# A change to a kernel

A Trainium2 kernel in raw Bass. Each change is traced through the code before it is run; then its result is given, and at the end why.

## The inputs

From the reference program:

~~~python
D_MODEL = 1024
BATCH = 1
SEQ = 256
DEPTH = 2
HEAD_DIM = 64
MIX_WIDTH = D_MODEL
N_HEADS_A = (MIX_WIDTH // 2) // (2 * HEAD_DIM)
DV_A = 2 * HEAD_DIM
N_HEADS_B = (MIX_WIDTH // 2) // HEAD_DIM
DILATED_PATTERNS = ((128, 1), (512, 4), (2048, 16))
N_HEADS_C = (MIX_WIDTH // 2) // HEAD_DIM
MOBA_BLOCK = 256
MOBA_TOPK = 3
MOBA_Q_CHUNK = 16
N_HEADS_D = (MIX_WIDTH // 2) // HEAD_DIM
FORGET_BIAS_INIT = 4.0
Q_BLOCK = 128
NUM_BUCKETS = 32
MAX_DISTANCE = 128
N_BIAS_HEADS = max(N_HEADS_A + N_HEADS_B, N_HEADS_C)
D_FF = -(-8 * D_MODEL // (3 * 256)) * 256
LN_EPS = 1e-5
DEEPNORM_ALPHA = (2 * DEPTH) ** 0.25
DEEPNORM_BETA = (8 * DEPTH) ** -0.25
ATTN_SCALE = HEAD_DIM ** -0.5
AB_SIZES = [N_HEADS_A * 2 * HEAD_DIM, N_HEADS_A * 2 * HEAD_DIM, N_HEADS_A * DV_A,
            N_HEADS_B * HEAD_DIM, N_HEADS_B * HEAD_DIM, N_HEADS_B * HEAD_DIM]
CD_SIZES = [N_HEADS_C * HEAD_DIM] * 3 + [N_HEADS_D * HEAD_DIM] * 3 + [N_HEADS_D]
IN_AB = sum(AB_SIZES)
TOP_K = 2
def setup_inputs(seed=0):
    out = dict(first_inputs(seed))
    for name, value in second_inputs(seed + 1).items():
        if name != "x":
            out[name + "_2"] = value
    return out
def setup_inputs(seed=0):
    import zlib
    import numpy as np
    out = dict(_drawn_inputs(seed))
    spreads = {}
    factors = {'diff_subln_g': 27.407,
     'conv_ln_b_2': 5.718,
     'lru_b_r_2': 8.0,
     'lru_b_i_2': 8.0,
     'b_group_2': 10.112,
     'b_expert_2': 13.875,
     'g_ple_2': 6.911,
     'conv_dw_b_2': 3.276}
    for name, (base, spread) in spreads.items():
        noise = np.random.default_rng([zlib.crc32(name.encode()), seed]).standard_normal(out[name].shape)
        drawn = base * np.exp(spread * noise) if base else spread * noise
        out[name] = jnp.asarray(drawn.astype(out[name].dtype))
    for name, factor in factors.items():
        out[name] = (out[name] * factor).astype(out[name].dtype)
    return out
~~~

## The kernel

This version passes the check below. Parts that the changes do not touch are left out, as marked.

~~~python
import math
from contextlib import ExitStack
import numpy as np
import concourse.bass as bass
from concourse import mybir
# ... lines 6 to 11 stand in the diff
T = 256
TT = T // P
D = 1024
KT = D // P
DEPTH = 2
DH = 64
D_FF = 2816
FT = D_FF // P
# ... lines 20 to 27 left out
CT = 4
# ... lines 29 to 32 left out
RING = 4
UNIT = 2048
ARING = 2
# ... lines 36 to 39 left out
VEC_AT = {}
_at = 0
for _name, _n in VECS:
    VEC_AT[_name] = _at
    _at += _n
N_VEC = _at
# ... lines 46 to 49 left out
UNIT_AT = {}
_at = 0
for _name, _n in STAGES:
    UNIT_AT[_name] = _at
    _at += _n
N_UNITS = _at
BANK_AT = {"v0": 0, "qk0": 4, "fi0": 12, "v1": 34, "qk1": 38, "fi1": 46, "z": 68}
NORMS = [("heads", 4), ("ln0", 8), ("ln1", 8), ("ln2", 8), ("ln3", 8), ("mix", 8), ("ple_proj", 8),
         ("conv", 4), ("ffn", 8), ("gate", 8), ("final", 8)]
SQ_AT = {}
# ... lines 60 to 65 left out
STAGED = 8
ADA_PIECES = 48
# ... lines 68 to 90 left out
            "head_rows": rows, "flip": np.ascontiguousarray(ident[::-1])}
# ... lines 92 to 98 stand in the diff
        wring = sb("wring", [P, RING, UNIT])
        aring = sb("aring", [P, ARING, UNIT])
        w13 = sb("w13", [P, 4, 4096])
        arena = sb("arena", [P, 8192])
# ... lines 103 to 108 left out
        vec = sb("vec", [P, N_VEC])
# ... lines 110 to 113 left out
        w_forget = sb("w_forget", [P, KT, 8])
        ada = sb("ada", [P, DEPTH, 48])
        ada_raw = sb("ada_raw", [P, 4])
        drv = sb("drv", [P, 4, 5, 8])
        mins = sb("mins", [P, MAPS, 2])
        den = sb("den", [P, MAPS, 2])
        small = sb("small", [P, 64])
# ... lines 121 to 124 left out
        qk = arena[:, 0:4096].rearrange("p (n t) -> p n t", t=T)
        val = arena[:, 4096:6144].rearrange("p (a n) -> p a n", a=TT)
        o = arena[:, 6144:8192].rearrange("p (n t) -> p n t", t=T)
        bias = arena2[:, 0:17 * 256].rearrange("p (n t) -> p n t", t=256)
# ... lines 129 to 131 left out
        gate_s = arena[:, FT * T:(FT + 2) * T].rearrange("p (n t) -> p n t", t=T)
# ... lines 133 to 144 left out
        cat = arena[:, 0:2048].rearrange("p (n t) -> p n t", t=T)
# ... lines 146 to 172 left out
        added_in, bias_rows = d_flat[0:16, 512:896], d_flat[0:16, 1536:1920]
# ... lines 174 to 180 stand in the diff
            return half(4 + n // 2, n % 2)
        consts_in = sem("consts_in")
        x_in = sem("x_in")
# ... lines 184 to 189 stand in the diff
        ada_done = sem("ada_done")
        silu_c = sem("silu_c")
        dve_seq, act_seq, pool_seq = sem("dve_seq"), sem("act_seq"), sem("pool_seq")
# ... lines 193 to 198 stand in the diff
        prob_ready, pt_mm, pt_copied, o_mm, o_copied = (sem(n) for n in (
            "prob_ready", "pt_mm", "pt_copied", "o_mm", "o_copied"))
        fd_mm, fd_in, fd_abs, fd_exp, fd_ready, fd_head = (sem(n) for n in (
            "fd_mm", "fd_in", "fd_abs", "fd_exp", "fd_ready", "fd_head"))
        head_std, o_ready = sem("head_std"), sem("o_ready")
        resid, centred, normed = sem("resid"), sem("centred"), sem("normed")
# ... lines 205 to 211 left out
        conv_done, dve_taps = sem("conv_done"), sem("dve_taps")
# ... lines 213 to 215 left out
        conv_norm, cat_ready = sem("conv_norm"), sem("cat_ready")
        xr_ready, gates_mm, gates_act, lru_l, lru_t, lru_u, gelu_a, gelu_b = (sem(n) for n in (
            "xr_ready", "gates_mm", "gates_act", "lru_l", "lru_t", "lru_u", "gelu_a", "gelu_b"))
# ... lines 219 to 237 left out
        def each_unit(eng, n, first, body, peel=0):
            for j in range(peel):
                body(j, None, j)
            whole = (n - peel) // RING
            if whole >= 2:
                with eng.Fori(0, whole) as i:
                    for k in range(RING):
                        body(peel + k, i, peel + k + i * RING)
                at = peel + whole * RING
            else:
                at = peel
            for j in range(at, n):
                body(j, None, j)
# ... lines 251 to 260 stand in the diff
                        ins = nce.scalar_tensor_tensor(conv[:, j, :], u_pad[:, j, t:t + T],
                                                       V("conv_w", j * CONV_W + t), conv[:, j, :], ALU.mult, ALU.add)
                    else:
                        ins = nce.tensor_scalar(conv[:, j, :], u_pad[:, j, 0:T], V("conv_w", j * CONV_W),
                                                V("conv_b", j), ALU.mult, ALU.add)
                    ins.then_inc(conv_done if t == CONV_W - 1 else taps, 1)
        block = ctx.enter_context(nc.Block())
        @block.sync
        def _(sp):
            def small_loads(loads, signal):
                for dst, src in loads:
                    sp.dma_start(dst, src).then_inc(signal, 16)
            small_loads(((table_in, a["table"]), (hot_in, a["hot"]), (added_in, a["added"]), (flip_in, a["flip"]),
# ... lines 274 to 280 stand in the diff
                    sp.dma_start(w13[:, 2 * which + s, :], a["w3" if which else "w1"][e2, s]).then_inc(
                        w13_loaded[which], 16)
            def load_w2(e2):
                for s in range(2):
                    sp.dma_start(arena[:, 4096 * s:4096 * (s + 1)], a["w2"][e2, s]).then_inc(w2_loaded, 16)
# ... lines 286 to 290 left out
            small_loads(((lam_in[:], a["lam_in"]), (bias[:, 16, :], a["causal"]), (w_forget[:], a["w_forget"]),
                         (w_route[:], a["w_route"]), (fsmall[0:8, 0:1], a["forget_b"]),
                         (fsmall[:, 1:9], a["head_rows"])), later_in)
# ... lines 294 to 311 stand in the diff
                load_w13(e2, 0)
                sp.wait_ge(up3, n)
                load_w13(e2, 1)
                sp.wait_ge(y1_mm, n)
# ... lines 316 to 328 left out
        def _(pool):
            seq = [0]
# ... lines 331 to 334 left out
            def ada_piece(k):
                if k >= STAGED + ARING:
                    pool.wait_ge(ada_done, k - ARING + 1)
                pool.dma_start(aring[:, k % ARING, :], a["ada"][k]).then_inc(a_loaded[k % ARING], 16)
            def pieces(lo, hi):
                for k in range(lo, hi):
# ... lines 341 to 349 stand in the diff
                    pool.wait_ge(normed, 8 * q + kt + 1)
                    nc.gpsimd.tensor_scalar(x[:, kt, :], d[:, kt, :], drv[:, q, 3, kt:kt + 1],
                                            drv[:, q, 4, kt:kt + 1], ALU.mult, ALU.add).then_inc(x_ready, 1)
# ... lines 353 to 361 stand in the diff
            link(nc.gpsimd.memset(cb[:], 0.0))
# ... lines 363 to 378 left out
        def _(pe):
            def unit(base, j, i):
                slot = (base + j) % RING
                pe.wait_ge(w_loaded[slot], (turn(j, i, base, RING) + 1) * 16)
                return slot
            def bank(stage, j, i):
                n = BANK_AT[stage] + j
# ... lines 386 to 440 stand in the diff
                base = SQ_AT[norm]
                for kt in range(n):
                    pe.wait_ge(sq_ready, base + kt + 1)
# ... lines 444 to 450 left out
            def attention(layer):
# ... lines 452 to 474 left out
                for i, (single, maps) in enumerate(items):
# ... lines 476 to 490 left out
                    if single:
                        hd = (maps[0] % 8) + 8 * (maps[0] // 8)
                        lo, width, at = hd * DH, DH, (hd % 2) * DH
                    else:
                        lo, width, at = i * P, P, 0
                    nc.tensor.matmul(psum[at:at + width, b, 0:T], val[:, 0, lo:lo + width], prob_t[:, i % 2, 0:T],
                                     start=True, stop=False)
                    nc.tensor.matmul(psum[at:at + width, b, P:T], val[:, 1, lo:lo + width], prob_t[:, i % 2, T:T + P],
                                     start=False, stop=True).then_inc(o_mm, 1)
# ... lines 500 to 513 stand in the diff
                    pe.wait_ge(bias_in, 16)
# ... lines 515 to 523 left out
                if layer == 0:
                    base = SQ_AT["heads"]
                    for i in range(4):
# ... lines 527 to 545 stand in the diff
                for kt in range(2):
                    last = nc.tensor.matmul(y_ps(n), wring[:, slot, kt * D + n * P:kt * D + (n + 1) * P],
                                            pt_in[:, kt, :], start=kt == 0, stop=kt == 1)
            last.then_inc(unit_done, 1)
# ... lines 550 to 570 left out
            for j in range(CT):
# ... lines 572 to 587 stand in the diff
            for b in range(4):
# ... lines 589 to 670 left out
            pe.wait_ge(sgt_c, n_all + 1)
# ... lines 672 to 678 stand in the diff
            act = act_e_
            seq = [0]
            f_act = ctx_act = None
            Id, Cp = ACT.Identity, ACT.Copy
            def A(out_ap, in_ap, func, **kw):
                return nc.scalar.activation(out_ap, in_ap, func, **kw)
# ... lines 685 to 697 left out
            act.dma_start(scratch, bias_rows).then_inc(bias_out, 16)
# ... lines 699 to 710 stand in the diff
                def exps(maps):
# ... lines 712 to 726 left out
            def layer_norm(q):
# ... lines 728 to 730 left out
                deviation(f"ln{q}", KT, D, eps_ln)
# ... lines 732 to 748 stand in the diff
                    act.wait_ge(later_in, LATER)
                    act.wait_ge(x_ready, 17)
                    A(f_x[0:8, :], psum[0:8, 3, 0:T], Id, bias=fsmall[0:8, 0:1]).then_inc(fd_in, 1)
# ... lines 752 to 760 left out
                if layer == 0:
                    for i in range(4):
                        act.wait_ge(o_copied, i + 1)
                        square("heads", i, o[:, i, :])
# ... lines 765 to 782 stand in the diff
            act.wait_ge(pad_zero, 2)
            for j in range(8):
                act.wait_ge(unit_done, UNIT_AT["z"] + j + 1)
                if j < 4:
                    if j >= 2:
                        act.wait_ge(bank_free, BANK_AT["z"] + j - 1)
                    A(gate_s[:, j % 2, :], half(j % 2, 1), ACT.Sigmoid).then_inc(gate_done, 1)
                else:
# ... lines 791 to 796 stand in the diff
# ... lines 797 to 800 left out
            for g in range(2):
                act.wait_ge(gates_mm, g + 1)
                for j in range(CT):
                    ins = A((g_r, g_i)[g][:, j, :], half(4 + 2 * g + j // 2, j % 2), ACT.Sigmoid,
                            bias=V("b_i" if g else "b_r", j))
# ... lines 806 to 817 left out
            deviation("conv", CT, 512, eps_rms)
# ... lines 819 to 824 stand in the diff
            deviation("ffn", KT, D, eps_rms)
# ... lines 826 to 865 left out
        def _(dve):
# ... lines 867 to 874 left out
            def ada_piece(k, slot, turn_, cols, bias_cols):
                if turn_ is None:
                    dve.wait_ge(staged_in[k], 16)
                else:
                    dve.wait_ge(a_loaded[slot], (turn_ + (1 - STAGED // ARING)) * 16)
                for t in range(2):
                    w = (staged(k) if turn_ is None else aring[:, slot, :])[:, t * D:(t + 1) * D]
                    v.tensor_tensor_reduce(out=w, in0=w, in1=cb[:], scale=1.0, scalar=0.0, op0=ALU.mult, op1=ALU.add,
                                           accum_out=ada_raw[:, 2 * slot + t:2 * slot + t + 1]).then_inc(ada_sum, 1)
                dve.wait_ge(ada_sum, k * 2 + 2)
                v.tensor_tensor(cols, ada_raw[:, 2 * slot:2 * slot + 2], bias_cols, ALU.add).then_inc(ada_done, 1)
            ada_cols = ada[:].rearrange("p l n -> p (l n)")
# ... lines 887 to 897 stand in the diff
                    link(stt(drv[:, q, 1, :], part(l, sc), 1.0, g, ALU.add, ALU.mult))
                    link(stt(drv[:, q, 2, :], part(l, sc), 1.0, b, ALU.add, ALU.mult))
                    link(v.tensor_tensor(drv[:, q, 2, :], drv[:, q, 2, :], part(l, sh), ALU.add))
                alpha = ALPHA if q < 3 else 1.0
                link(v.tensor_scalar(drv[:, q, 3, :], g, alpha, None, ALU.mult))
                v.tensor_scalar(drv[:, q, 4, :], b, alpha, None, ALU.mult).then_inc(drv_ready, 1)
                dve.wait_ge(drv_ready, q + 2)
# ... lines 905 to 919 left out
# ... lines 920 to 936 stand in the diff
# ... lines 937 to 942 left out
                def shift(maps):
# ... lines 944 to 976 left out
                def take_o(i, single, maps):
                    dve.wait_ge(o_mm, 12 * layer + i + 1)
                    tile, at, width = (maps[0] // 2, (maps[0] % 2) * DH, DH) if single else (i, 0, P)
# ... lines 980 to 994 left out
# ... lines 995 to 1005 stand in the diff
                    stt(d[:, kt, :], y_ps(kt), drv[:, q, 0, kt:kt + 1], x[:, kt, :], ALU.mult, ALU.add).then_inc(resid, 1)
                dve.wait_ge(mean_mm, q + 1)
                for kt in range(KT):
                    stt(d[:, kt, :], half(2, 0), -1.0 / D, d[:, kt, :], ALU.mult, ALU.add).then_inc(centred, 1)
# ... lines 1010 to 1021 stand in the diff
# ... lines 1022 to 1037 left out
                if layer == 0:
                    dve.wait_ge(std_ready, 1)
# ... lines 1040 to 1063 stand in the diff
            link(stt(small[:, 20:24], small[:, 40:44], 2.0, small[:, 20:24], ALU.mult, ALU.add))
            link(v.tensor_scalar(small[:, 20:24], small[:, 20:24], 8.0, None, ALU.mult))
            dve.wait_ge(pad_zero, 2)
# ... lines 1067 to 1074 stand in the diff
                    w = V("lru_w", j * LRU_W + t)
# ... lines 1076 to 1100 left out
            v.tensor_tensor(cat[:, CT:2 * CT, :], t_c, lru_g, ALU.mult).then_inc(lru_u, 5)
            dve.wait_ge(mean_mm, 5)
            for j in range(CT):
                stt(conv[:, j, :], half(2, 0), -1.0 / 512, conv[:, j, :], ALU.mult, ALU.add).then_inc(conv_norm, 1)
# ... lines 1105 to 1110 stand in the diff
            rms("ffn", x, "g_ffn", h, h_ready)
            dve.wait_ge(rc_in, 32)
            dve.wait_ge(route_mm, 1)
            tiles = lambda ap, n: ap.unsqueeze(1).to_broadcast([P, TT, n])
# ... lines 1115 to 1223 left out
    for layer, w in enumerate((ab, cd)):
# ... lines 1225 to 1239 left out
    ada = f["w_ada"].reshape(DEPTH, D, 24, 2, P).transpose(0, 2, 4, 3, 1).reshape(ADA_PIECES, P, UNIT)
# ... lines 1241 to 1266 left out
~~~

## The check

Each version is built for the chip and then run in the instruction-level simulator with its race detector on. The run must end, and the outputs must be finite and agree with the reference within bounds. A version can fail by a data race, a semaphore race, a deadlock, NaN or inf, wrong values, a read of memory that it has not written, or a refusal by the build. The simulator fills memory that was never written with NaN and refuses most reads of bytes that still belong to an earlier tile.

## Change 1, to the kernel above

~~~diff
--- before.py
+++ after.py
@@ -6,6 +6,7 @@
 from concourse.alu_op_type import AluOpType as ALU
 ACT = mybir.ActivationFunctionType
 F32 = mybir.dt.float32
+F32R = mybir.dt.float32r
 I32 = mybir.dt.int32
 AX_X = mybir.AxisListType.X
 P = 128
@@ -92,7 +93,9 @@
 def build(nc, a, out):
     ctx = ExitStack()
     with ctx:
+        where = {}
         def sb(name, shape, dt=F32):
+            where[name] = (nc.sbuf_base + 31) // 32 * 32
             return ctx.enter_context(nc.sbuf_tensor(name, shape, dt))
         def sem(name):
             return ctx.enter_context(nc.semaphore(name))
@@ -174,7 +177,13 @@
         psum = ctx.enter_context(nc.psum_tensor("psum", [P, 8, 512], F32))
         def staged(k):
             return w13[:, k // 2, (k % 2) * UNIT:(k % 2 + 1) * UNIT]
-        reversed_rows = w13[:, 0, :]
+        reversed_rows = w13[:].rearrange("p a n -> p (a n)")[:, 10240:14336]
+        def view(name, tensor, at, shape, dt=F32R):
+            return nc.alloc_sbuf_tensor_at(name, shape, dt, offset=where[tensor] + at)
+        w_hi, w_lo = view("w_hi", "w13", 0, [P, 2, UNIT]), view("w_lo", "w13", 16384, [P, 2, UNIT])
+        h_hi, h_lo = view("h_hi", "h", 0, [P, KT, T]), view("h_lo", "w13", 32768, [P, KT, T])
+        h_lo32 = view("h_lo32", "w13", 32768, [P, KT, T], F32)
+        act_hi, act_lo = view("act_hi", "arena", 0, [P, FT, T]), view("act_lo", "w13", 40960, [P, FT, T])
         def half(bank, i):
             return psum[:, bank, i * T:(i + 1) * T]
         def y_ps(n):
@@ -184,6 +193,9 @@
         later_in = sem("later_in")
         staged_in = [sem(f"staged_in{i}") for i in range(STAGED)]
         w_loaded = [sem(f"w_loaded{i}") for i in range(RING)]
+        w_hi_ready, w_split = sem("w_hi_ready"), sem("w_split")
+        hi_ready, lo_ready = sem("hi_ready"), sem("lo_ready")
+        act_split = sem("act_split")
         unit_done = sem("unit_done")
         bank_free = sem("bank_free")
         a_loaded = [sem(f"a_loaded{i}") for i in range(ARING)]
@@ -193,6 +205,7 @@
         bias_mm, bias_row, bias_out, bias_in = sem("bias_mm"), sem("bias_row"), sem("bias_out"), sem("bias_in")
         flip_mm, flipped = sem("flip_mm"), sem("flipped")
         drv_ready = sem("drv_ready")
+        h_whole, act_high = sem("h_whole"), sem("act_high")
         h_ready = sem("h_ready")
         x_ready = sem("x_ready")
         score_mm, score_rd, exp_done = sem("score_mm"), sem("score_rd"), sem("exp_done")
@@ -251,10 +264,20 @@
         def turn(j, i, base, period):
             t = (base + j) // period
             return t if i is None else t + i * (RING // period)
-        H_VERSION = {"v0": 1, "fi0": 2, "v1": 3, "fi1": 4, "z": 5, "route": 6, "pg": 7}
-        ADA_H = 8
-        def convolve(eng, nce, tiles, taps):
+        PLE, PG = UNIT_AT["ple"], UNIT_AT["pg"]
+        def split_no(k):
+            return k if k < PLE else k - 1
+        def unit_of(n):
+            return n if n < PLE else n + 1
+        def split_waits(eng, k, i):
+            n = split_no(k)
+            if n >= 2:
+                done = unit_of(n - 2) + 1
+                eng.wait_ge(unit_done, done if i is None else i * RING + done)
+            return n
+        def convolve(eng, nce, tiles, taps, between):
             for t in range(CONV_W):
+                between(t)
                 for k, j in enumerate(tiles):
                     if t:
                         eng.wait_ge(taps, 2 * (t - 1) + k + 1)
@@ -274,7 +297,10 @@
                          (vec[:], a["vecs"]), (cst[:], a["consts"])), consts_in)
             def load_unit(k):
                 if k >= RING:
-                    sp.wait_ge(unit_done, k - RING + 1)
+                    if k - RING == PLE:
+                        sp.wait_ge(unit_done, PLE + 1)
+                    else:
+                        sp.wait_ge(w_split, split_no(k - RING) + 1)
                 sp.dma_start(wring[:, k % RING, :], a["units"][k]).then_inc(w_loaded[k % RING], 16)
             def load_w13(e2, which):
                 for s in range(2):
@@ -294,18 +320,15 @@
             def unit_groups(lo, hi):
                 with sp.Fori(lo, hi) as i:
                     for k in range(RING):
-                        sp.wait_ge(unit_done, i * RING + (k - RING + 1))
+                        sp.wait_ge(w_split, i * RING + (k - RING + 1))
                         sp.dma_start(wring[:, k, :], a["units"][i * RING + k]).then_inc(w_loaded[k], 16)
-            early = UNIT_AT["fi0"] // RING + 1
-            unit_groups(1, early)
-            sp.wait_ge(ada_done, STAGED)
-            sp.wait_ge(flip_mm, 2)
+            groups = PLE // RING
+            unit_groups(1, groups)
+            for k in range(RING * groups, N_UNITS):
+                load_unit(k)
+            sp.wait_ge(unit_done, UNIT_AT["wout"] + 4)
             load_w13(0, 0)
             load_w13(0, 1)
-            unit_groups(early, N_UNITS // RING)
-            for k in range(RING * (N_UNITS // RING), N_UNITS):
-                load_unit(k)
-            sp.wait_ge(unit_done, UNIT_AT["wout"] + 4)
             load_w2(0)
             def load_pair(e2, n):
                 sp.wait_ge(up1, n)
@@ -341,9 +364,10 @@
                     ada_piece(k)
             pool.wait_ge(staged_in[STAGED - 1], 16)
             pieces(8, 10)
-            pool.wait_ge(h_ready, 8)
+            pool.wait_ge(hi_ready, 8)
+            pool.wait_ge(lo_ready, 8)
             nc.gpsimd.tensor_scalar(x[:], x[:], ALPHA, None, ALU.mult).then_inc(x_ready, 1)
-            pieces(10, 26)
+            pieces(10, 22)
             def layer_norm_x(q):
                 pool.wait_ge(drv_ready, q + 2)
                 for kt in range(KT):
@@ -353,9 +377,10 @@
             layer_norm_x(0)
             with pool.Fori(0, 11) as i:
                 for s in range(ARING):
-                    pool.wait_ge(ada_done, i * 2 + (26 + s - ARING + 1))
-                    pool.dma_start(aring[:, s, :], a["ada"][i * 2 + (26 + s)]).then_inc(a_loaded[s], 16)
+                    pool.wait_ge(ada_done, i * 2 + (22 + s - ARING + 1))
+                    pool.dma_start(aring[:, s, :], a["ada"][i * 2 + (22 + s)]).then_inc(a_loaded[s], 16)
             layer_norm_x(1)
+            pieces(44, 48)
             layer_norm_x(2)
             layer_norm_x(3)
             pool.wait_ge(ada_done, ADA_PIECES)
@@ -386,55 +411,88 @@
                 if n >= 2:
                     pe.wait_ge(bank_free, n - 1 if i is None else i * RING + (n - 1))
                 return n % 2
-            def to_features(stage, n_units, h_needed, src=h, src_ready=None):
+            def split_unit(base, j, i):
+                n = split_no(base + j) + 1
+                pe.wait_ge(w_split, n if i is None else i * RING + n)
+                return split_no(base + j) % 2
+            def high(version, kt, first):
+                if first:
+                    pe.wait_ge(hi_ready, 8 * version + kt + 1)
+            def low(version, kt, first):
+                if first:
+                    pe.wait_ge(lo_ready, 8 * version + kt + 1)
+            def to_features(stage, n_units, version):
                 base = UNIT_AT[stage]
                 def body(j, i, idx):
-                    slot, b = unit(base, j, i), bank(stage, j, i)
+                    slot, b = split_unit(base, j, i), bank(stage, j, i)
+                    w = lambda part, kt, s: part[:, slot, kt * 256 + s * P:kt * 256 + (s + 1) * P]
                     for s in range(2):
                         for kt in range(KT):
-                            if j == 0 and s == 0 and h_needed:
-                                pe.wait_ge(h_ready, h_needed + kt + 1)
-                            last = nc.tensor.matmul(half(b, s), wring[:, slot, kt * 256 + s * P:kt * 256 + (s + 1) * P],
-                                                    src[:, kt, :], start=kt == 0, stop=kt == KT - 1)
+                            high(version, kt, j == 0 and s == 0)
+                            nc.tensor.matmul(half(b, s), w(w_hi, kt, s), h_hi[:, kt, :], start=kt == 0 and s == 0,
+                                             stop=False, skip_group_check=True)
+                            nc.tensor.matmul(half(b, s), w(w_lo, kt, s), h_hi[:, kt, :], start=False, stop=False,
+                                             skip_group_check=True)
+                    for s in range(2):
+                        for kt in range(KT):
+                            low(version, kt, j == 0 and s == 0)
+                            last = nc.tensor.matmul(half(b, s), w(w_hi, kt, s), h_lo[:, kt, :], start=False,
+                                                    stop=kt == KT - 1, skip_group_check=True)
                     last.then_inc(unit_done, 1)
                 each_unit(pe, n_units, base, body)
-            def to_tokens(stage, n_units, h_needed):
+            def to_tokens(stage, n_units, version):
                 base = UNIT_AT[stage]
                 def body(j, i, idx):
-                    slot, b = unit(base, j, i), bank(stage, j, i)
+                    slot, b = split_unit(base, j, i), bank(stage, j, i)
+                    w = lambda part, kt: part[:, slot, kt * 256:(kt + 1) * 256]
+                    tok = lambda part, kt, t: part[:, kt, t * P:(t + 1) * P]
                     for t in range(TT):
                         for kt in range(KT):
-                            if j == 0 and t == 0:
-                                pe.wait_ge(h_ready, h_needed + kt + 1)
-                            last = nc.tensor.matmul(half(b, t), h[:, kt, t * P:(t + 1) * P],
-                                                    wring[:, slot, kt * 256:(kt + 1) * 256],
-                                                    start=kt == 0, stop=kt == KT - 1)
+                            high(version, kt, j == 0 and t == 0)
+                            nc.tensor.matmul(half(b, t), tok(h_hi, kt, t), w(w_hi, kt), start=kt == 0 and t == 0,
+                                             stop=False, skip_group_check=True)
+                            nc.tensor.matmul(half(b, t), tok(h_hi, kt, t), w(w_lo, kt), start=False, stop=False,
+                                             skip_group_check=True)
+                    for t in range(TT):
+                        for kt in range(KT):
+                            low(version, kt, j == 0 and t == 0)
+                            last = nc.tensor.matmul(half(b, t), tok(h_lo, kt, t), w(w_hi, kt), start=False,
+                                                    stop=kt == KT - 1, skip_group_check=True)
                     last.then_inc(unit_done, 1)
                 each_unit(pe, n_units, base, body)
-            def to_y(stage, src, wait):
+            def to_y(stage, version):
                 base = UNIT_AT[stage]
                 for j in range(4):
-                    slot = unit(base, j, None)
+                    slot = split_unit(base, j, None)
+                    w = lambda part, kt, s: part[:, slot, kt * 256 + s * P:kt * 256 + (s + 1) * P]
                     for s in range(2):
                         for kt in range(KT):
-                            if j == 0 and s == 0:
-                                wait(kt)
-                            last = nc.tensor.matmul(y_ps(2 * j + s), wring[:, slot, kt * 256 + s * P:kt * 256 + (s + 1) * P],
-                                                    src[:, kt, :], start=kt == 0, stop=kt == KT - 1)
+                            high(version, kt, j == 0 and s == 0)
+                            nc.tensor.matmul(y_ps(2 * j + s), w(w_hi, kt, s), h_hi[:, kt, :],
+                                             start=kt == 0 and s == 0, stop=False, skip_group_check=True)
+                            nc.tensor.matmul(y_ps(2 * j + s), w(w_lo, kt, s), h_hi[:, kt, :], start=False,
+                                             stop=False, skip_group_check=True)
+                    for s in range(2):
+                        for kt in range(KT):
+                            low(version, kt, j == 0 and s == 0)
+                            last = nc.tensor.matmul(y_ps(2 * j + s), w(w_hi, kt, s), h_lo[:, kt, :], start=False,
+                                                    stop=kt == KT - 1, skip_group_check=True)
                     last.then_inc(unit_done, 1)
-            def ffn_out(stage, n_fi):
+            def ffn_out(stage, layer):
                 base = UNIT_AT[stage]
                 def body(j, i, idx):
-                    slot = unit(base, j, i)
-                    pe.wait_ge(bank_free, n_fi + 2 * idx + 2)
+                    slot = split_unit(base, j, i)
+                    pe.wait_ge(act_split, FT * layer + 2 * idx + 2)
                     for s in range(2):
+                        tile = lambda part: part[:, bass.ds(idx * 2 + s, 1), :] if i is not None else part[:, 2 * j + s, :]
                         for n in range(KT):
-                            rhs = act[:, bass.ds(idx * 2 + s, 1), :] if i is not None else act[:, 2 * j + s, :]
-                            last = nc.tensor.matmul(y_ps(n), wring[:, slot, s * D + n * P:s * D + (n + 1) * P],
-                                                    rhs,
-                                                    start=j == 0 and s == 0 and n % 2 == 0,
-                                                    stop=i is None and j == FT // 2 - 1 and s == 1,
-                                                    skip_group_check=True)
+                            w = lambda part: part[:, slot, s * D + n * P:s * D + (n + 1) * P]
+                            for part_w, part_a in ((w_hi, act_hi), (w_lo, act_hi), (w_hi, act_lo)):
+                                last = nc.tensor.matmul(
+                                    y_ps(n), w(part_w), tile(part_a),
+                                    start=j == 0 and s == 0 and n % 2 == 0 and part_w is w_hi and part_a is act_hi,
+                                    stop=i is None and j == FT // 2 - 1 and s == 1 and part_a is act_lo,
+                                    skip_group_check=True)
                     last.then_inc(unit_done, 1)
                 each_unit(pe, FT // 2, base, body, peel=1)
             def sum_squares(norm, out_ap, n):
@@ -500,14 +558,15 @@
             pe.wait_ge(consts_in, CONSTS)
             nc.tensor.matmul(psum[0:16, 2, 0:384], table_in, hot_in, start=True, stop=True).then_inc(bias_mm, 1)
             for layer in range(DEPTH):
-                hv = 16 * layer
-                to_tokens(f"v{layer}", 4, hv)
-                to_features(f"qk{layer}", 8, 0)
+                version = 3 * layer
+                to_tokens(f"v{layer}", 4, version)
+                to_features(f"qk{layer}", 8, version)
                 if layer == 1:
                     pe.wait_ge(later_in, LATER)
-                    for kt in range(KT):
-                        last = nc.tensor.matmul(psum[0:8, 3, 0:T], w_forget[:, kt, :], h[:, kt, :],
-                                                start=kt == 0, stop=kt == KT - 1)
+                    for part in (h_hi, h_lo):
+                        for kt in range(KT):
+                            last = nc.tensor.matmul(psum[0:8, 3, 0:T], w_forget[:, kt, :], part[:, kt, :].bitcast(F32),
+                                                    start=kt == 0 and part is h_hi, stop=kt == KT - 1 and part is h_lo)
                     last.then_inc(fd_mm, 1)
                     pe.wait_ge(fd_in, 1)
                 else:
@@ -527,19 +586,13 @@
                         pe.wait_ge(sq_ready, base + i + 1)
                         nc.tensor.matmul(half(2 + i // 2, i % 2), ones, sq[:, i % 2, :], start=True,
                                          stop=True).then_inc(sq_used, 1)
-                n_o = 12 if layer == 0 else 28
-                def wait_o(kt, layer=layer, n_o=n_o):
-                    if layer == 0 and kt == 0:
-                        pe.wait_ge(o_ready, 4)
-                    if kt == 0:
-                        pe.wait_ge(o_copied, n_o)
-                to_y(f"wo{layer}", o, wait_o)
+                to_y(f"wo{layer}", version + 1)
                 layer_norm(2 * layer)
-                to_features(f"fi{layer}", 22, hv + 8)
-                ffn_out(f"fo{layer}", BANK_AT[f"fi{layer}"])
+                to_features(f"fi{layer}", 22, version + 2)
+                ffn_out(f"fo{layer}", layer)
                 layer_norm(2 * layer + 1)
             sum_squares("mix", half(3, 0), KT)
-            to_features("z", 8, 32)
+            to_features("z", 8, 6)
             slot = unit(UNIT_AT["ple"], 0, None)
             pe.wait_ge(ple_in, 16)
             for n in range(KT):
@@ -572,16 +625,12 @@
                 last = nc.tensor.matmul(half(2, 0), ones, conv[:, j, :], start=j == 0, stop=j == CT - 1)
             last.then_inc(mean_mm, 1)
             sum_squares("conv", half(3, 0), CT)
-            def wait_cat(kt):
-                if kt == 0:
-                    pe.wait_ge(cat_ready, 4)
-                    pe.wait_ge(lru_u, 8)
-            to_y("wout", cat, wait_cat)
+            to_y("wout", 7)
             sum_squares("ffn", half(3, 0), KT)
             for t in range(TT):
                 for kt in range(KT):
                     if t == 0:
-                        pe.wait_ge(h_ready, 40 + kt + 1)
+                        pe.wait_ge(h_ready, kt + 1)
                     last = nc.tensor.matmul(psum[:, 0, t * 64:t * 64 + 36], h[:, kt, t * P:(t + 1) * P],
                                             w_route[:, kt, :], start=kt == 0, stop=kt == KT - 1)
             last.then_inc(route_mm, 1)
@@ -672,7 +721,15 @@
             scatter(False, True).then_inc(scattered, 1)
             sum_squares("gate", half(3, 0), KT)
             pe.wait_ge(x_ready, 49)
-            to_y("pg", h, lambda kt: pe.wait_ge(h_ready, 48 + kt + 1))
+            for j in range(4):
+                slot = unit(PG, j, None)
+                for s in range(2):
+                    for kt in range(KT):
+                        if j == 0 and s == 0:
+                            pe.wait_ge(h_ready, 8 + kt + 1)
+                        last = nc.tensor.matmul(y_ps(2 * j + s), wring[:, slot, kt * 256 + s * P:kt * 256 + (s + 1) * P],
+                                                h[:, kt, :], start=kt == 0, stop=kt == KT - 1)
+                last.then_inc(unit_done, 1)
             sum_squares("final", half(3, 0), KT)
         @block.scalar
         def _(act_e_):
@@ -699,12 +756,25 @@
             act.wait_ge(drv_ready, 1)
             act.wait_ge(x_in, 16)
             for kt in range(KT):
-                A(h[:, kt, :], x[:, kt, :], Id, scale=small[:, kt:kt + 1], bias=ada[:, 0, kt:kt + 1]).then_inc(h_ready, 1)
+                A(h_hi[:, kt, :], x[:, kt, :], Id, scale=small[:, kt:kt + 1], bias=ada[:, 0, kt:kt + 1]).then_inc(hi_ready, 1)
+            for k in range(2):
+                act.wait_ge(w_loaded[k], 16)
+                A(w_hi[:, k, :], wring[:, k, :], Cp).then_inc(w_hi_ready, 1)
             act.wait_ge(bias_out, 16)
             toeplitz = bass.AP(scratch.tensor, 0, [[1, P], [384, 16], [1, 256]])
             act.dma_start(reversed_rows.rearrange("p (n t) -> p n t", t=256), toeplitz).then_inc(bias_in, 16)
             act.wait_ge(lam_sum, 2)
             A(small[:, 12:14], small[:, 10:12], ACT.Exp).then_inc(lam_exp, 1)
+            def split(k, i=None):
+                if k == PLE or k >= PG:
+                    return
+                n = split_waits(act, k, i)
+                act.wait_ge(w_loaded[k % RING], ((k // RING + 1) if i is None else i + (k // RING + 1)) * 16)
+                A(w_hi[:, n % 2, :], wring[:, k % RING, :], Cp).then_inc(w_hi_ready, 1)
+            def high_parts(src, wait):
+                for kt in range(KT):
+                    wait(kt)
+                    A(h_hi[:, kt, :], src[:, kt, :], Cp).then_inc(hi_ready, 1)
             def attention(layer):
                 items = [(0, [2 * i, 2 * i + 1]) for i in range(4)] if layer == 0 else [(1, [i]) for i in range(8)]
                 items += [(1, [8 + i]) for i in range(8)]
@@ -732,17 +802,19 @@
                 if q < 3:
                     for kt in range(KT):
                         act.wait_ge(normed, 8 * q + kt + 1)
-                        A(h[:, kt, :], d[:, kt, :], Id, scale=drv[:, q, 1, kt:kt + 1],
-                          bias=drv[:, q, 2, kt:kt + 1]).then_inc(h_ready, 1)
+                        A(h_hi[:, kt, :], d[:, kt, :], Id, scale=drv[:, q, 1, kt:kt + 1],
+                          bias=drv[:, q, 2, kt:kt + 1]).then_inc(hi_ready, 1)
             for layer in range(DEPTH):
                 for j in range(4):
                     act.wait_ge(unit_done, UNIT_AT[f"v{layer}"] + j + 1)
                     A(val[:, :, j * 256:(j + 1) * 256], psum[:, j % 2, :].rearrange("p (a n) -> p a n", a=TT),
                       Cp).then_inc(bank_free, 1)
+                    split(UNIT_AT[f"v{layer}"] + j + 2)
                 def take_qk(j, i, idx, layer=layer):
                     act.wait_ge(unit_done, UNIT_AT[f"qk{layer}"] + idx + 1)
                     dst = (arena[:, bass.ds(idx * 512, 512)] if i is not None else arena[:, j * 512:(j + 1) * 512])
                     A(dst, psum[:, j % 2, :], Cp, scale=-DH ** -0.5 if j % 4 < 2 else 1.0).then_inc(bank_free, 1)
+                    split(UNIT_AT[f"qk{layer}"] + j + 2, i)
                 each_unit(act, 8, 0, take_qk)
                 if layer == 1:
                     act.wait_ge(fd_mm, 1)
@@ -765,18 +837,30 @@
                     act.wait_ge(sq_used, 4)
                     A(d_flat[:, 0:1024], psum[:, 2:4, :].rearrange("p b n -> p (b n)"), ACT.Sqrt, scale=1.0 / P,
                       bias=eps_ln).then_inc(std_ready, 1)
+                def wait_o(kt, layer=layer):
+                    if kt == 0:
+                        act.wait_ge(o_copied, 28 if layer else 12)
+                    if layer == 0 and kt < 4:
+                        act.wait_ge(o_ready, kt + 1)
+                high_parts(o, wait_o)
+                for j in range(4):
+                    split(UNIT_AT[f"wo{layer}"] + j + 2)
                 layer_norm(2 * layer)
                 def gate(j, i, idx, layer=layer):
                     n = BANK_AT[f"fi{layer}"] + j
                     act.wait_ge(unit_done, UNIT_AT[f"fi{layer}"] + idx + 1)
-                    act.wait_ge(bank_free, BANK_AT[f"fi{layer}"] + idx - 1)
+                    if i is not None or j >= 2:
+                        act.wait_ge(act_split, FT * layer + idx - 1)
                     A(gate_s[:, j % 2, :], half(j % 2, 0), ACT.Silu).then_inc(gate_done, 1)
-                each_unit(act, 22, 0, gate)
+                    split(UNIT_AT[f"fi{layer}"] + j + 2, i)
+                each_unit(act, 22, 0, gate, peel=2)
+                each_unit(act, FT // 2, 0, lambda j, i, idx, layer=layer: split(UNIT_AT[f"fo{layer}"] + j + 2, i), peel=1)
                 layer_norm(2 * layer + 1)
             for kt in range(KT):
                 act.wait_ge(x_ready, 25 + kt + 1)
                 square("mix", kt, x[:, kt, :])
             deviation("mix", KT, D, eps_rms)
+            high_parts(h_lo32, lambda kt: act.wait_ge(h_whole, kt + 1))
             A(small[:, 28:32], V("lam", 0, 4), ACT.Abs).then_inc(lru_abs, 1)
             act.wait_ge(lru_abs, 1)
             A(small[:, 28:32], small[:, 28:32], ACT.Exp, scale=-1.0).then_inc(lru_abs, 1)
@@ -791,6 +875,8 @@
                     act.wait_ge(bank_free, BANK_AT["z"] + 4)
                     A(l_pad[:, j - 4, PL:PL + T], half(j % 2, 0), Cp)
                     A(lru_g[:, j - 4, :], half(j % 2, 1), ACT.Gelu_apprx_tanh).then_inc(bank_free, 1)
+                split(UNIT_AT["z"] + j + 2)
+            split(UNIT_AT["wout"] + 1)
             act.wait_ge(unit_done, UNIT_AT["ple"] + 1)
             act.wait_ge(ada_done, ADA_PIECES)
             A(aring[:, 0, :], psum[:, 4:8, :].rearrange("p b n -> p (b n)"), Cp).then_inc(e_copied, 1)
@@ -819,6 +905,14 @@
             for j in range(CT):
                 act.wait_ge(conv_norm, 4 + j + 1)
                 A(cat[:, j, :], conv[:, j, :], ACT.Silu, scale=V("conv_ln_g", j), bias=V("conv_ln_b", j)).then_inc(cat_ready, 1)
+            def wait_cat(kt):
+                if kt < CT:
+                    act.wait_ge(cat_ready, kt + 1)
+                else:
+                    act.wait_ge(lru_u, 8)
+            high_parts(cat, wait_cat)
+            split(UNIT_AT["wout"] + 2)
+            split(UNIT_AT["wout"] + 3)
             for kt in range(KT):
                 act.wait_ge(x_ready, 33 + kt + 1)
                 square("ffn", kt, x[:, kt, :])
@@ -887,11 +981,36 @@
             def pieces(lo, hi):
                 for k in range(lo, hi):
                     ada_piece(k, k % 2, None if k < STAGED else k // 2, ada_cols[:, 2 * k:2 * k + 2], V("b_ada", 2 * k, 2))
+            def split(k, i=None):
+                if k == PLE or k >= PG:
+                    return
+                n = split_waits(dve, k, i)
+                dve.wait_ge(w_hi_ready, n + 1 if i is None else i * RING + (n + 1))
+                v.tensor_tensor(w_lo[:, n % 2, :], wring[:, k % RING, :], w_hi[:, n % 2, :].bitcast(F32),
+                                ALU.subtract).then_inc(w_split, 1)
+            def low_parts(version, src):
+                for kt in range(KT):
+                    dve.wait_ge(hi_ready, 8 * version + kt + 1)
+                    v.tensor_tensor(h_lo[:, kt, :], src[:, kt, :], h_hi[:, kt, :].bitcast(F32), ALU.subtract).then_inc(lo_ready, 1)
+            def scaled_low_parts(version, src, scale, shift):
+                for kt in range(KT):
+                    seq[0] += 1
+                    v.tensor_scalar(h_lo32[:, kt, :], src[:, kt, :], scale[:, kt:kt + 1], shift[:, kt:kt + 1], ALU.mult,
+                                    ALU.add).then_inc(dve_seq, 1)
+                for kt in range(KT):
+                    dve.wait_ge(dve_seq, seq[0] - KT + kt + 1)
+                    dve.wait_ge(hi_ready, 8 * version + kt + 1)
+                    v.tensor_tensor(h_lo[:, kt, :], h_lo32[:, kt, :], h_hi[:, kt, :].bitcast(F32), ALU.subtract).then_inc(lo_ready, 1)
+            def piece_at(k, i, step=RING // 2):
+                if i is None:
+                    return pieces(k, k + 1)
+                ada_piece(i * step + k, k % 2, i * (step // 2) + k // 2, ada_cols[:, bass.ds(i * (2 * step) + 2 * k, 2)],
+                          vec[:, bass.ds(i * (2 * step) + (VEC_AT["b_ada"] + 2 * k), 2)])
             def derive(q):
                 layer = q // 2
                 part = lambda l, n: ada[:, l, 8 * n:8 * n + 8]
                 g, b = V("ln_g", 8 * q, 8), V("ln_b", 8 * q, 8)
-                dve.wait_ge(ada_done, ADA_PIECES if q else 24)
+                dve.wait_ge(ada_done, (20, 32, 48, 48)[q])
                 link(v.tensor_scalar(drv[:, q, 0, :], part(layer, 5 if q % 2 else 2), 1.0, None, ALU.add))
                 if q < 3:
                     l, sc, sh = ((0, 4, 3), (1, 1, 0), (1, 4, 3))[q]
@@ -920,17 +1039,24 @@
             pieces(0, 8)
             dve.wait_ge(ada_done, 8)
             v.tensor_scalar(small[:, 0:8], ada[:, 0, 8:16], 1.0, None, ALU.add).then_inc(drv_ready, 1)
+            dve.wait_ge(drv_ready, 1)
+            dve.wait_ge(x_in, 16)
+            scaled_low_parts(0, x, small[:, 0:8], ada[:, 0, 0:8])
+            split(0)
+            split(1)
             dve.wait_ge(later_in, LATER)
             for n in range(2):
                 l0, l1 = lam_in[:, 128 * n:128 * n + 64], lam_in[:, 128 * n + 64:128 * n + 128]
                 v.tensor_tensor_reduce(out=l0, in0=l0, in1=l1, scale=1.0, scalar=0.0, op0=ALU.mult, op1=ALU.add,
                                        accum_out=small[:, 10 + n:11 + n]).then_inc(lam_sum, 1)
-            pieces(8, 24)
+            for j in range(12):
+                split(UNIT_AT["v0"] + j + 2)
+                if j < 10:
+                    pieces(8 + j, 9 + j)
             dve.wait_ge(lam_exp, 1)
             link(v.tensor_tensor(small[:, 14:15], small[:, 13:14], small[:, 12:13], ALU.subtract))
             link(v.tensor_scalar(small[:, 14:15], small[:, 14:15], -LAMBDA_INIT, None, ALU.add))
             link(v.tensor_scalar(small[:, 15:16], V("subln_g"), 1.0 - LAMBDA_INIT, None, ALU.mult))
-            derive(0)
             def attention(layer):
                 items = [(0, [2 * i, 2 * i + 1]) for i in range(4)] if layer == 0 else [(1, [i]) for i in range(8)]
                 items += [(1, [8 + i]) for i in range(8)]
@@ -995,11 +1121,12 @@
             def invert(norm):
                 dve.wait_ge(std_ready, NORM_NO[norm] + 1)
                 link(v.reciprocal(rstd[:], rstd[:]))
+            H_BEFORE = (2, 3, 5, 6)
             def layer_norm(q):
                 if q % 2:
                     dve.wait_ge(unit_done, UNIT_AT[f"fo{q // 2}"] + 11)
                 dve.wait_ge(x_ready, 1 + 8 * q)
-                dve.wait_ge(h_ready, 8 * q + 8)
+                dve.wait_ge(hi_ready, 8 * H_BEFORE[q])
                 for kt in range(KT):
                     if q % 2 == 0:
                         dve.wait_ge(unit_done, UNIT_AT[f"wo{q // 2}"] + kt // 2 + 1)
@@ -1010,12 +1137,19 @@
                 invert(f"ln{q}")
                 for kt in range(KT):
                     v.tensor_tensor(d[:, kt, :], d[:, kt, :], rstd[:], ALU.mult).then_inc(normed, 1)
+                if q < 3:
+                    dve.wait_ge(normed, 8 * q + 8)
+                    scaled_low_parts(H_BEFORE[q], d, drv[:, q, 1, :], drv[:, q, 2, :])
             def rms(norm, src, gain, dst, signal):
                 invert(norm)
                 for kt in range(KT):
                     stt(dst[:, kt, :], src[:, kt, :], V(gain, kt), rstd[:], ALU.mult, ALU.mult).then_inc(signal, 1)
             for layer in range(DEPTH):
                 if layer == 1:
+                    for j in range(12):
+                        split(UNIT_AT["v1"] + j + 2)
+                        if j < 6:
+                            pieces(42 + j, 43 + j)
                     derive(2)
                     derive(3)
                     dve.wait_ge(fd_exp, 1)
@@ -1040,24 +1174,38 @@
                     link(v.reciprocal(d_flat[:, 0:1024], d_flat[:, 0:1024]))
                     for i in range(4):
                         stt(o[:, i, :], o[:, i, :], small[:, 15:16], d[:, i, :], ALU.mult, ALU.mult).then_inc(o_ready, 1)
+                low_parts(3 * layer + 1, o)
+                for j in range(4):
+                    split(UNIT_AT[f"wo{layer}"] + j + 2)
+                    if layer == 0 and j < 2:
+                        pieces(18 + j, 19 + j)
+                if layer == 0:
+                    derive(0)
                 layer_norm(2 * layer)
                 def gated(j, i, idx, layer=layer):
                     dve.wait_ge(gate_done, 22 * layer + idx + 1)
-                    dst = act[:, bass.ds(idx, 1), :] if i is not None else act[:, j, :]
-                    v.tensor_tensor(dst, gate_s[:, j % 2, :], half(j % 2, 1), ALU.mult).then_inc(bank_free, 1)
+                    tile = lambda part: part[:, bass.ds(idx, 1), :] if i is not None else part[:, j, :]
+                    n = FT * layer + idx
+                    v.tensor_tensor(gate_s[:, j % 2, :], gate_s[:, j % 2, :], half(j % 2, 1), ALU.mult).then_inc(bank_free, 1)
+                    dve.wait_ge(bank_free, BANK_AT[f"fi{layer}"] + idx + 1)
+                    v.tensor_copy(tile(act_hi), gate_s[:, j % 2, :]).then_inc(act_high, 1)
+                    dve.wait_ge(act_high, n + 1)
+                    v.tensor_tensor(tile(act_lo), gate_s[:, j % 2, :], tile(act_hi).bitcast(F32), ALU.subtract).then_inc(act_split, 1)
+                    split(UNIT_AT[f"fi{layer}"] + j + 2, i)
+                    if layer == 0 and j % 2 == 0:
+                        piece_at(20 + j // 2, i)
+                each_unit(dve, FT, 0, gated, peel=2)
+                def behind_ffn_out(j, i, idx, layer=layer):
+                    split(UNIT_AT[f"fo{layer}"] + j + 2, i)
                     if layer == 0:
-                        if i is None:
-                            pieces(24 + j, 25 + j)
-                        else:
-                            k = idx + 24
-                            ada_piece(k, j % 2, (24 + j) // 2 + i * 2, ada_cols[:, bass.ds(k * 2, 2)],
-                                      vec[:, bass.ds(k * 2 + VEC_AT["b_ada"], 2)])
-                each_unit(dve, 22, 0, gated)
+                        piece_at(31 + j, i, RING)
+                each_unit(dve, FT // 2, 0, behind_ffn_out, peel=1)
                 if layer == 0:
-                    pieces(46, 48)
                     derive(1)
                 layer_norm(2 * layer + 1)
-            rms("mix", x, "g_mix", h, h_ready)
+            rms("mix", x, "g_mix", h_lo32, h_whole)
+            dve.wait_ge(h_whole, 8)
+            low_parts(6, h_lo32)
             dve.wait_ge(lru_abs, 2)
             log1p(small[:, 28:32], small[:, 32:36], small[:, 36:40], small[:, 40:44])
             link(v.tensor_scalar(small[:, 20:24], V("lam", 0, 4), -1.0, 0.0, ALU.mult, ALU.max))
@@ -1067,8 +1215,11 @@
             for j in range(CT):
                 dve.wait_ge(gate_done, 44 + j + 1)
                 v.tensor_tensor(u_pad[:, j, PU:PU + T], gate_s[:, j % 2, :], half(j % 2, 0), ALU.mult).then_inc(bank_free, 1)
+                split(UNIT_AT["z"] + j + 2)
             dve.wait_ge(bank_free, BANK_AT["z"] + 4)
-            convolve(dve, v, (0, 1), dve_taps)
+            convolve(dve, v, (0, 1), dve_taps, between=lambda t: split(UNIT_AT["z"] + 6 + t // 8) if t in (4, 12) else None)
+            split(UNIT_AT["wout"])
+            split(UNIT_AT["wout"] + 1)
             dve.wait_ge(bank_free, BANK_AT["z"] + 8)
             for j in range(CT):
                 for t in range(LRU_W):
@@ -1105,6 +1256,9 @@
             invert("conv")
             for j in range(CT):
                 v.tensor_tensor(conv[:, j, :], conv[:, j, :], rstd[:], ALU.mult).then_inc(conv_norm, 1)
+            low_parts(7, cat)
+            split(UNIT_AT["wout"] + 2)
+            split(UNIT_AT["wout"] + 3)
             for kt in range(KT):
                 dve.wait_ge(unit_done, UNIT_AT["wout"] + kt // 2 + 1)
                 v.tensor_tensor(x[:, kt, :], x[:, kt, :], y_ps(kt), ALU.add).then_inc(x_ready, 1)
~~~

### Trace

1. Hunks in order.
   - `F32R`, `where`, and views `w_hi`, `w_lo`, `h_lo`/`h_lo32`, `act_lo` over w13, `h_hi` over h, `act_hi` over arena. `reversed_rows` moves.
   - New semaphores `w_hi_ready`, `w_split`, `hi_ready`, `lo_ready`, `act_split`, `h_whole`, `act_high`.
   - `split_no`, `unit_of`, `split_waits`; `convolve` gains `between`.
   - SP: ring reuse waits on `w_split`; w13 loads move behind wout.
   - Pool: ada pieces regrouped as 10-21, 22-43, 44-47.
   - PE: three products per tile in banks 0/1 and 4-7; forget matmul; `to_y` by version; pg by hand.
   - ACT: high parts and `split`. DVE: low parts, `split`, `piece_at`, new `derive` thresholds, a three-step `gated`.

2. Do the views fit and collide? w13 is 4*4096*4 = 65536 bytes. `w_hi` takes 0-16384, `w_lo` to 32768, `h_lo` to 40960, `act_lo` 22*1024 more, to 63488. `act_hi` ends at 22528 bytes in arena, exactly where `gate_s` (element 5632) starts. `reversed_rows` is elements 10240-14336, bytes 40960-57344, under `act_lo` only.

3. Is w13 overwritten while staged ada pieces still live there? Piece k is bytes 8192k. ACT writes `w_hi` and issues the reversed_rows DMA after `act.wait_ge(drv_ready, 1)`, which DVE raises after `dve.wait_ge(ada_done, 8)`. DVE's `h_lo32` and `w_lo` follow the same wait. `act_lo` is first written in the fi0 stage, after PE has passed the flip, attention and wo0. All ordered.

4. Unit numbers, from the stage lengths used: v0 0, qk0 4, wo0 12, fi0 16, fo0 38, v1 49, qk1 53, wo1 61, fi1 65, fo1 87, z 98, ple 106, wout 107, pg 111. ACT splits 0,1; then 2-5, 6-13, 14-17, 18-39, 40-50, 51-54, 55-62, 63-66, 67-88, 89-99, 100-107 with 106 skipped, then 108, 109, 110. DVE splits 0,1; 2-13; 14-17; 18-39; 40-50; 51-62; 63-66; 67-88; 89-99; 100-103; then `98 + 6 + t // 8` at t=4 and 12 gives 104 and 105; then 107-110. Both lists are complete and equal if CONV_W exceeds 12; that constant is not printed.

5. Are split slots protected? Split 18 waits `unit_done` 17 (unit 16 consumed slot 0). In the loop, j=2, i=3 gives k=20 plus 12, split 32, waiting 12+19=31, unit 30 done. Across ple: k=109, n=108, `unit_of(106)+1` = 108, wout unit 0 done. k=107, n=106, waits 105. PE wout 0 waits `w_split` 107 and reads slot 106%2=0, as written. DVE waits `w_hi_ready` n+1 before its increment, so `w_split` covers both halves.

6. Ring reuse: `groups` = 26, loading 4-103. Load 4i+k waits `w_split` 4i+k-3, the split of the unit four back. Load 110 waits `unit_done` 107, since ple is read raw. Load 111 waits `w_split` 107, 114 waits 110; 110 splits exist. SP then waits `unit_done` 111 before `load_w13`, after every use of the views.

7. Can z lock? PE unit 104 needs split 104; ACT does it after z4, with `unit_done` 103. DVE does it at t=4, needing the same value and `w_hi_ready` 105. z4 needs `bank_free` 71, from the DVE gating loop before. ACT split 108 needs load 108, which waits `w_split` 105, the t=4 split. No cycle. Splits 109 and 110 stand after `high_parts(cat)` and `low_parts(7, cat)`, so wout 0 and 1 can run.

8. Do the `start` flags lose partial sums? In `to_y`, y_ps(2j) and y_ps(2j+1) share bank 4+j. Start falls on kt=0, s=0 only; it clears the bank's written bits, and the s=1 half then overwrites on its first product, as the Trainium skill's PSUM page describes for two groups with disjoint columns. `to_features`, `to_tokens` behave alike. In `ffn_out` start falls at j=0 (peeled), s=0, n even, on the hi*hi product only; n odd comes after in the same bank. Stop falls at j=10, outside the loop (1 + 8 + 2 trips). The forget group starts once, on `h_hi`.

9. Versions: 0 v0, 1 wo0, 2 fi0, 3 v1, 4 wo1, 5 fi1, 6 z, 7 wout. `H_BEFORE` (2,3,5,6) gives waits 16, 24, 40, 48 and low versions 2, 3, 5. ACT rewrites `h_hi` for o after `o_copied`, which follows all PE qk reads. DVE rewrites `h_lo32` in a norm after the wo or fo `unit_done`. For mix, DVE overwrites `h_lo32` in place only after `hi_ready` shows ACT has read that tile. `scaled_low_parts` waits its own dve_seq between write and read; a DVE read of a DVE result needs a wait that covers the write or an explicit drain.

10. Pool's in-place scaling of x: it waits `hi_ready` 8 and `lo_ready` 8; each DVE read of x precedes a subtract that raised `lo_ready`. Closed.

11. Ada pieces: DVE takes 8-17, 18-19, then derive(0) at 20, covering columns 0-39, which is part 4. Gated even j takes 20, then 21+2i, 22+2i up to 30. ffn_out takes 31, 32-39, 40, 41; derive(1) needs 32. Pool piece 21 waits `ada_done` 20, then x norm 0 waits `drv_ready` 2, which derive(0) gives. Piece 43 waits 42, reached before layer_norm(1). Pieces 42-47 come in layer 1 on DVE; Pool loads 44-47 behind x norm 1. Piece 21: turn 10, wait (10-3)*16, the seventh load of slot 1 (9, 11, ... 21). Holds.

12. `gated`: ACT refills gate_s slot idx%2 after `act_split` 22*layer+idx-1, the final read of idx-2. PE waits `act_split` 2idx+2 tiles. `bank_free` fires on the PSUM read, after ACT's Silu of the same bank through `gate_done`. Closed.

13. `h_ready` now counts 8 for ffn and 8 for gate; route waits kt+1, pg waits 8+kt+1. `convolve` has a required `between`; the only printed call supplies it. Any other call is in left-out lines and cannot be judged.

14. Operands: subtracts read F32 bitcasts and write F32R in SBUF; both matmul operands are F32R. Acceptance of overlapping placed tensors is builder behaviour that the lines do not show.

15. Forecast: no fault found. The riskiest access is the reuse of w_hi/w_lo slots around the skipped ple unit, closed by `unit_of(n - 2) + 1`. The residual risk lies in the placement helper and unprinted calls. The version should pass.

Verdict before the run: it passes the check (chance of passing: 77 in 100).

### Result

The version passed the check.

## Why change 1 passed

A near version read memory that it had not written, or went out of bounds:

~~~text
RuntimeError: Attempt to read data for sbuf tensor h (id: 12) accessed memory that's potentially conflicting with
  - h_hi_51 (line 182, 
~~~

From that version to this one:

~~~diff
--- before.py
+++ after.py
@@ -564,8 +564,8 @@
                 if layer == 1:
                     pe.wait_ge(later_in, LATER)
-                    for part in (h, h_lo32):
+                    for part in (h_hi, h_lo):
                         for kt in range(KT):
-                            last = nc.tensor.matmul(psum[0:8, 3, 0:T], w_forget[:, kt, :], part[:, kt, :],
-                                                    start=kt == 0 and part is h, stop=kt == KT - 1 and part is h_lo32)
+                            last = nc.tensor.matmul(psum[0:8, 3, 0:T], w_forget[:, kt, :], part[:, kt, :].bitcast(F32),
+                                                    start=kt == 0 and part is h_hi, stop=kt == KT - 1 and part is h_lo)
                     last.then_inc(fd_mm, 1)
                     pe.wait_ge(fd_in, 1)
@@ -992,5 +992,5 @@
                 for kt in range(KT):
                     dve.wait_ge(hi_ready, 8 * version + kt + 1)
-                    v.tensor_tensor(h_lo[:, kt, :], src[:, kt, :], h[:, kt, :], ALU.subtract).then_inc(lo_ready, 1)
+                    v.tensor_tensor(h_lo[:, kt, :], src[:, kt, :], h_hi[:, kt, :].bitcast(F32), ALU.subtract).then_inc(lo_ready, 1)
             def scaled_low_parts(version, src, scale, shift):
                 for kt in range(KT):
@@ -1001,5 +1001,5 @@
                     dve.wait_ge(dve_seq, seq[0] - KT + kt + 1)
                     dve.wait_ge(hi_ready, 8 * version + kt + 1)
-                    v.tensor_tensor(h_lo[:, kt, :], h_lo32[:, kt, :], h[:, kt, :], ALU.subtract).then_inc(lo_ready, 1)
+                    v.tensor_tensor(h_lo[:, kt, :], h_lo32[:, kt, :], h_hi[:, kt, :].bitcast(F32), ALU.subtract).then_inc(lo_ready, 1)
             def piece_at(k, i, step=RING // 2):
                 if i is None:
@@ -1191,5 +1191,5 @@
                     v.tensor_copy(tile(act_hi), gate_s[:, j % 2, :]).then_inc(act_high, 1)
                     dve.wait_ge(act_high, n + 1)
-                    v.tensor_tensor(tile(act_lo), gate_s[:, j % 2, :], tile(act), ALU.subtract).then_inc(act_split, 1)
+                    v.tensor_tensor(tile(act_lo), gate_s[:, j % 2, :], tile(act_hi).bitcast(F32), ALU.subtract).then_inc(act_split, 1)
                     split(UNIT_AT[f"fi{layer}"] + j + 2, i)
                     if layer == 0 and j % 2 == 0:
~~~

The change lays several names over one set of bytes: `h_hi` over `h`, `act_hi` over arena, and `h_lo` and `h_lo32` over one part of w13. The most fragile place is a read under one name of bytes last written under another.

ACT writes the high parts as `A(h_hi[:, kt, :], ...)`. The passing version subtracts `h_hi[:, kt, :].bitcast(F32)`, so the F32 read keeps the tensor that owns the bytes. The near version read `h[:, kt, :]` there. Its message refuses exactly that: "sbuf tensor h (id: 12)" against "h_hi_51".

The message names no instruction. Likely it is the first such subtract, in `scaled_low_parts` for version 0. The forget matmul over `(h, h_lo32)` and the `tile(act)` subtract had the same form; whether each would be refused is not run.

Where names do alternate, each tile is rewritten before it is read. `scaled_low_parts` writes and reads `h_lo32` before writing that tile of `h_lo`, and `rms("ffn", x, "g_ffn", h, h_ready)` writes `h` before the route matmul reads it.

The deciding rule is the check's refusal of bytes that belong to another tensor, shown by the message. The semaphore order is the same in both versions, and on a chip both names are the same addresses; no chip run shows it.

The trace in hindsight. The forecast was right. Step 14 came nearest to the deciding point: it saw that "subtracts read F32 bitcasts" but did not say that the name under the bitcast matters, and left overlapping tensors as "builder behaviour". The pass settles that doubt for these placements. Steps 5, 6 and 9 soundly close slot reuse, ring reuse and version order.

False: step 14, "both matmul operands are F32R". The changed forget matmul takes `w_forget` in F32 and `part[:, kt, :].bitcast(F32)`. Step 15 put the main risk in the split slots, while the near version broke on names.

Step 4 rests on the unprinted CONV_W and stage list, step 13 on unprinted calls; the pass settles both.

To carry over. When a change lays a second tensor of another dtype over bytes in use, list for every read the name that last wrote those bytes, and check that a read in the other dtype goes through a bitcast of that name.
